# A change to a kernel

A Trainium2 kernel in raw Bass. Each change is traced through the code before it is run; then its result is given, and at the end why.

## The inputs

From the reference program:

~~~python
D_MODEL = 1024
BATCH = 1
SEQ = 256
DEPTH = 2
D_MIX = D_MODEL
D_POOL = D_MIX // 2
POOL_WINDOWS = (2, 4, 8, 16)
N_POOL_GROUPS = len(POOL_WINDOWS)
POOL_GROUP_DIM = D_POOL // N_POOL_GROUPS
D_ATTN = D_MIX - D_POOL
NA_HEAD_DIM = 32
NA_HEADS = D_ATTN // NA_HEAD_DIM
D_IN = D_POOL + 3 * D_ATTN
GRID_W = 64
NA_KH_MAX = 8
NA_KW = 16
D_FF = 4 * D_MODEL
N_EXPERTS = 8
TOP_K = 2
D_FF_EXPERT = (7 * D_MODEL) // 2
MOE_BLOCK = 256
RMS_EPS = 1e-6
N_DENSE = (DEPTH + 1) // 2
N_MOE = DEPTH // 2
kernel_name = 'hybrid_pool_natten_moe_encoder'
_drawn_inputs = setup_inputs
def setup_inputs(seed: int = 0) -> dict:
    key = jax.random.key(seed)
    ks = jax.random.split(key, 17)
    f32 = jnp.float32
    def nrm(k, shape, scale):
        return jax.random.normal(k, shape, f32) * scale
    def gain(k, shape):
        return 1.0 + 0.05 * jax.random.normal(k, shape, f32)
    return {
        'x': nrm(ks[0], (BATCH, SEQ, D_MODEL), 1.0),
        'mix_norm_pre': gain(ks[1], (DEPTH, D_MODEL)),
        'mix_norm_post': gain(ks[2], (DEPTH, D_MODEL)),
        'ffn_norm_pre': gain(ks[3], (DEPTH, D_MODEL)),
        'ffn_norm_post': gain(ks[4], (DEPTH, D_MODEL)),
        'w_in': nrm(ks[5], (DEPTH, D_MODEL, D_IN), D_MODEL ** -0.5),
        'pool_w': nrm(ks[6], (DEPTH, N_POOL_GROUPS, POOL_GROUP_DIM, POOL_GROUP_DIM), POOL_GROUP_DIM ** -0.5),
        'pool_scale': gain(ks[7], (DEPTH, D_POOL)),
        'na_rpb': nrm(ks[8], (DEPTH, NA_HEADS, 2 * NA_KH_MAX - 1, 2 * NA_KW - 1), 0.1),
        'w_out': nrm(ks[9], (DEPTH, D_MIX, D_MODEL), D_MIX ** -0.5),
        'dense_w_gate': nrm(ks[10], (N_DENSE, D_MODEL, D_FF), D_MODEL ** -0.5),
        'dense_w_up': nrm(ks[11], (N_DENSE, D_MODEL, D_FF), D_MODEL ** -0.5),
        'dense_w_down': nrm(ks[12], (N_DENSE, D_FF, D_MODEL), D_FF ** -0.5),
        'moe_router': nrm(ks[13], (N_MOE, D_MODEL, N_EXPERTS), D_MODEL ** -0.5),
        'moe_w_gate': nrm(ks[14], (N_MOE, N_EXPERTS, D_MODEL, D_FF_EXPERT), D_MODEL ** -0.5),
        'moe_w_up': nrm(ks[15], (N_MOE, N_EXPERTS, D_MODEL, D_FF_EXPERT), D_MODEL ** -0.5),
        'moe_w_down': nrm(ks[16], (N_MOE, N_EXPERTS, D_FF_EXPERT, D_MODEL), D_FF_EXPERT ** -0.5),
    }
def setup_inputs(seed=0):
    import zlib
    import numpy as np
    out = dict(_drawn_inputs(seed))
    spreads = {}
    factors = {}
    for name, (base, spread) in spreads.items():
        noise = np.random.default_rng([zlib.crc32(name.encode()), seed]).standard_normal(out[name].shape)
        drawn = base * np.exp(spread * noise) if base else spread * noise
        out[name] = __import__('jax').numpy.asarray(drawn.astype(out[name].dtype))
    for name, factor in factors.items():
        out[name] = (out[name] * factor).astype(out[name].dtype)
    return out
~~~

## The kernel

This version passes the check below. Parts that the changes do not touch are left out, as marked.

~~~python
from contextlib import ExitStack
import concourse.bass as bass
from concourse import mybir
from concourse.alu_op_type import AluOpType as ALU
ACT = mybir.ActivationFunctionType
AX = mybir.AxisListType
F32 = mybir.dt.float32
F32R = mybir.dt.float32r
I32 = mybir.dt.int32
P = 128
D = 1024
DT = D // P
S = 256
NT = S // P
DEPTH = 2
C4 = 512
C2 = 256
HEADS = 16
HD = 32
ROWS, COLS = 4, 64
QC = 32
WIN = 40
WIN0 = 24
KWIN = 16
RPB_H, RPB_R = 15 * 31, 31
RW = 3 * RPB_H + 3 * RPB_R + (WIN - 1) + 8 + 1
MASKED = -1e30
EPS = 1e-6
POOL_PAD = 8
FE = 3584
DBLOCKS = 4096 // C4
EBLOCKS = FE // C4
NE = 8
CAP = 80
EXTRA = 2 * S // (CAP + 1)
ITEMS = NE + EXTRA
GROUPS = 8
RING = 3
STAGE = 3
MIX_LOADS = 6
DENSE_LOADS = 3 * DBLOCKS
PER_ITEM = 3 * EBLOCKS
MOE0 = 2 * MIX_LOADS + DENSE_LOADS
assert PER_ITEM % RING == 0 and 2 * PER_ITEM % STAGE == 0 and 2 * MOE0 % STAGE == 0
def ffn_order(blocks):
    order = [("gate", 0), ("up", 0)]
    for b in range(1, blocks):
        order += [("gate", b), ("down", b - 1), ("up", b)]
    return order + [("down", blocks - 1)]
DENSE = ffn_order(DBLOCKS)
EXPERT = ffn_order(EBLOCKS)
EXPERT[-3:] = [EXPERT[-2], EXPERT[-3], EXPERT[-1]]
K_ID, K_TRI, K_ONE = 0, P, 2 * P
K_IOTA = 3 * P
K_MASK = K_IOTA + CAP
K_EDGE = K_MASK + 2 * WIN
K_LT = K_EDGE + 64
K_EPS = K_LT + 64
K_ALL = K_EPS + 1
def mixing_first_load(layer):
    return layer * (MIX_LOADS + DENSE_LOADS)
def hybrid_encoder(nc, x, mix_pre, mix_post, ffn_pre, ffn_post, w_in, pool_w, pool_scale, rpb,
                   w_out, d_gate, d_up, d_down, router, e_gate, e_up, e_down, consts, out):
    with ExitStack() as ctx:
        def sem(name):
            return ctx.enter_context(nc.semaphore(name))
# ... lines 67 to 79 left out
        ring = sb("ring", [P, RING, 8 * C4])
        w_hi = sb("w_hi", [P, STAGE, 8 * C2], F32R)
        w_lo = sb("w_lo", [P, STAGE, 8 * C2], F32R)
        h = sb("h", [P, NT, D])
        hs = sb("hs", [P, NT, D])
# ... lines 85 to 118 left out
        rwords = (sb("rwords_a", [P, RW], over="pt23"),
                  sb("rwords_b", [P, RW], over="ypT_lo"))
        win_c = sb("win_c", [P, S + 2 * POOL_PAD], over="qT")
        win_d = sb("win_d", [P, S + 2 * POOL_PAD], over="qT", skip=2048)
        lgT = sb("lgT", [NE, S], over="win_a")
        ypT_hi = sb("ypT_hi", [P, 4, S], F32R, over="kT")
# ... lines 125 to 146 left out
        before = cst[:, K_LT:K_LT + 64].rearrange("p (e f) -> p e f", e=NE)
        biasv = bias[:, :].rearrange("p (h b i j) -> p h b i j", h=HEADS, b=2, i=ROWS)
        def query_order(ap):
            v = ap.rearrange("p (r b c) -> p r b c", b=2, r=ROWS)
            a = [list(d) for d in v.ap]
            return bass.AP(v.tensor, v.offset + QC - 1, a[:-1] + [[-1, QC]])
        def token_order(ap):
            v = ap.rearrange("p (n c) -> p n c", c=QC)
            a = [list(d) for d in v.ap]
            return bass.AP(v.tensor, v.offset + QC - 1, a[:-1] + [[-1, QC]])
        def pt(k):
            t = pt01 if k < 2 else pt23
            return t[:, k % 2, :].rearrange("p (k m q) -> p k m q", k=2, m=4)
        def columns_half(ap, c):
            return ap.rearrange("p (t n) -> p t n", t=DT)[:, :, c * C2:(c + 1) * C2]
        def halves(seq, rows_first):
            out_ = []
            for c in range(2):
                n = 2 * seq + c
                src = ring[:, seq % RING, :]
                hi, lo = w_hi[:, n % STAGE, :], w_lo[:, n % STAGE, :]
                if rows_first:
                    out_.append((src[:, c * 8 * C2:(c + 1) * 8 * C2], hi, lo))
                else:
                    out_.append((columns_half(src, c), hi.rearrange("p (t n) -> p t n", t=DT),
                                 lo.rearrange("p (t n) -> p t n", t=DT)))
            return out_
        def rows_first(seq):
            j = seq % (MIX_LOADS + DENSE_LOADS)
            return 4 <= j < MIX_LOADS or (j >= MIX_LOADS and DENSE[j - MIX_LOADS][0] == "down")
        pa, pb, pc, pd = (ctx.enter_context(nc.psum_tensor(n, [P, 2 * C4], F32)) for n in ("pa", "pb", "pc", "pd"))
        w_landed = [sem(f"w_landed{i}") for i in range(RING)]
        hi_ready = sem("hi_ready")
        split_ready = sem("split_ready")
        half_done = sem("half_done")
        cst_landed = sem("cst_landed")
        x_landed = sem("x_landed")
        rows_landed = sem("rows_landed")
        poolw_landed = sem("poolw_landed")
        gpre_landed = sem("gpre_landed")
        gpost_landed = sem("gpost_landed")
        router_landed = sem("router_landed")
        rwords_landed = [[sem(f"rwords_landed{layer}_{i}") for i in range(2)] for layer in range(DEPTH)]
        bias_part = sem("bias_part")
        cols_tp = sem("cols_tp")
        cols_ready = sem("cols_ready")
        squares = sem("squares")
        rms_pre = sem("rms_pre")
        hs_ready = sem("hs_ready")
        hs_tp = sem("hs_tp")
        hT_hi_ready = sem("hT_hi_ready")
        hT_ready = sem("hT_ready")
        fill_act = sem("fill_act")
        fill_dve = sem("fill_dve")
        qk_done = sem("qk_done")
        scored = sem("scored")
        negmax_ready = sem("negmax_ready")
        exp_done = sem("exp_done")
        prob_ready = sem("prob_ready")
        tp0_done = sem("tp0_done")
        tp1_done = sem("tp1_done")
        pt_dve = sem("pt_dve")
        pt_act = sem("pt_act")
        pv_done = sem("pv_done")
        pool_step = sem("pool_step")
        delta_ready = sem("delta_ready")
        delta_dve_ready = sem("delta_dve_ready")
        pmix_done = sem("pmix_done")
        ypT_hi_ready = sem("ypT_hi_ready")
# ... lines 216 to 221 left out
        dve_step = sem("dve_step")
# ... lines 223 to 257 left out
        def load_rwords(eng, layer, quarter):
            n = 4 * layer + quarter
            first = layer * HEADS * RPB_H + 4 * quarter * RPB_H + 7 * RPB_R + RPB_R // 2 - 8
            if n >= 2:
                eng.wait_ge(bias_part, 2 * (n - 1))
            for r in range(ROWS):
                src = bass.AP(rpb.tensor, first - RPB_R * r - (QC - 1), [[1, QC], [1, RW]])
                eng.dma_start(rwords[n % 2][QC * r:QC * (r + 1), :], src).then_inc(
                    rwords_landed[layer][quarter % 2], 16)
        def window_delta(eng, link, layer, g, bufs):
            w = 2 << g
            src, n = uT[:, g, :], S + 2 * POOL_PAD
            for k in range(g + 1):
                n -= 1 << k
                dst = bufs[k % 2]
                link(eng.tensor_tensor(dst[:, 0:n], src[:, 0:n], src[:, (1 << k):(1 << k) + n], ALU.add))
                src = dst
            at = POOL_PAD - w // 2
            mean = src[:, at:at + S]
            link(eng.tensor_scalar(mean, mean, 1.0 / w, None, ALU.mult))
            ends = bass.AP(src, mean.offset, [list(mean.ap[0]), [S - 8, 2], [1, 8]])
            link(eng.tensor_tensor(ends, ends, edge[:, g], ALU.mult))
            return eng.tensor_tensor(delta[:, g, :], mean, uT[:, g, POOL_PAD:POOL_PAD + S], ALU.subtract)
        MH = 2 * MOE0
        PH = 2 * PER_ITEM
        block = ctx.enter_context(nc.Block())
        @block.sync
        def _(sp):
            sp.dma_start(h[:, :, :], x[0].rearrange("(t p) n -> p t n", p=P)).then_inc(x_landed, 16)
            sp.dma_start(cst[:, :], consts).then_inc(cst_landed, 16)
            def load(seq, src, tiles):
                if seq >= RING:
                    sp.wait_ge(split_ready, 2 * (seq - RING) + 2)
                dst = ring[:, seq % RING, :].rearrange("p (t n) -> p t n", t=tiles)
                sp.dma_start(dst, src).then_inc(w_landed[seq % RING], 16)
            def by_tile(w):
                return w.rearrange("(t p) n -> p t n", p=P)
            for layer in range(DEPTH):
                s0 = mixing_first_load(layer)
                wi, wo = by_tile(w_in[layer]), by_tile(w_out[layer])
                for j, c in enumerate((1, 2, 3, 0)):
                    load(s0 + j, wi[:, :, c * C4:(c + 1) * C4], DT)
                    if layer == 0:
                        load_rwords(sp, 0, j)
                load(s0 + 4, wo[:, 4:8, :], 4)
                load(s0 + 5, wo[:, 0:4, :], 4)
                if layer == 0:
                    for j, (what, b) in enumerate(DENSE):
                        cut = slice(b * C4, (b + 1) * C4)
                        if what == "down":
                            load(MIX_LOADS + j, by_tile(d_down[0, cut]), 4)
                        else:
                            w = d_gate if what == "gate" else d_up
                            load(MIX_LOADS + j, by_tile(w[0])[:, :, cut], DT)
            def load_item(i, expert):
                views = {n: w[0, bass.ds(expert, 1)].rearrange("e (t p) n -> p (e t) n", p=P)
                         for n, w in (("gate", e_gate), ("up", e_up), ("down", e_down))}
                for j, (what, b) in enumerate(EXPERT):
                    src = views[what]
                    src = src[:, 4 * b:4 * b + 4, :] if what == "down" else src[:, :, b * C4:(b + 1) * C4]
                    n = 4 if what == "down" else DT
                    sp.wait_ge(split_ready, i * PH + MH + 2 * (j - RING) + 2)
                    sp.dma_start(ring[:, (MOE0 + j) % RING, :].rearrange("p (t n) -> p t n", t=n), src).then_inc(
                        w_landed[(MOE0 + j) % RING], 16)
            with sp.Fori(0, NE) as e:
                load_item(e, e)
            sp.wait_ge(plan_ready, 1)
            extra = sp.value_load(plan[0:1, 7:8], min_val=0, max_val=EXTRA)
            with sp.Fori(0, EXTRA) as n:
                with sp.If(n < extra):
                    expert = sp.value_load(plan[0:1, bass.ds(n, 1)], min_val=0, max_val=NE - 1)
                    load_item(n + NE, expert)
            for t in range(NT):
                sp.wait_ge(h_ready, 2 * 3 + t + 1)
                sp.dma_start(out[0, t * P:(t + 1) * P, :], h[:, t, :]).then_inc(out_landed, 16)
            sp.wait_ge(out_landed, 16 * NT)
        @block.gpsimd
        def _(pool):
            steps = [0]
            def link(ins):
                steps[0] += 1
                ins.then_inc(pool_step, 1)
                pool.wait_ge(pool_step, steps[0])
            def load_gpre(n):
                src = (mix_pre if n % 2 == 0 else ffn_pre)[n // 2]
                if n:
                    pool.wait_ge(hs_ready, 2 * n)
                pool.dma_start(gpre[:, :], src.partition_broadcast(P)).then_inc(gpre_landed, 16)
            def load_gpost(n):
                src = (mix_post if n % 2 == 0 else ffn_post)[n // 2]
                if n:
                    pool.wait_ge(h_ready, 2 * n)
                pool.dma_start(gpost[:, :], src.partition_broadcast(P)).then_inc(gpost_landed, 16)
            def build_bias(layer):
                for quarter in range(4):
                    n = 4 * layer + quarter
                    pool.wait_ge(rwords_landed[layer][quarter % 2], 64 * (quarter // 2 + 1))
                    for b in range(2):
                        at = rwords[n % 2][:, 8 - 8 * b:]
                        words = bass.AP(at.tensor, at.offset,
                                        [list(at.ap[0]), [RPB_H, 4], [RPB_R, ROWS], [1, WIN]])
                        m = mask[:, b, :].unsqueeze(1).unsqueeze(1).broadcast_to([P, 4, ROWS, WIN])
                        pool.tensor_tensor(biasv[:, 4 * quarter:4 * quarter + 4, b], words, m, ALU.add).then_inc(
                            bias_part, 1)
                    if layer and quarter < 2:
                        load_rwords(pool, layer, quarter + 2)
            def window_means(layer):
                pool.wait_ge(fill_act, 4 * layer + 4)
                for g in range(2):
                    window_delta(pool, link, layer, g, (win_a, win_b)).then_inc(delta_ready, 1)
                    pool.wait_ge(delta_ready, 2 * layer + g + 1)
            def plan_items():
                def f(c, n):
                    return rt[:, c:c + n]
                def te(ap):
                    return ap.rearrange("p (t e) -> p t e", t=NT)
                gates, pos, cnt = f(80, 16), f(96, 16), f(112, 8)
                extras, base, inc, tmp8 = f(120, 8), f(128, 8), f(136, 8), f(216, 8)
                rho, slots, item, tmp = f(144, 16), f(160, 16), f(176, 16), f(192, 16)
                row = f(208, 8)
                big = f(256, 64).rearrange("p (e f) -> p e f", e=NE)
                def sum_last(dst, src, n):
                    while n > 2:
                        n //= 2
                        lo, hi = (src[..., 0:n], src[..., n:2 * n])
                        link(pool.tensor_tensor(lo, lo, hi, ALU.add))
                    link(pool.tensor_tensor(dst, src[..., 0:1], src[..., 1:2], ALU.add))
                pool.wait_ge(slots_ready, 1)
                link(pool.tensor_scalar(extras, cnt, CAP + 0.5, None, ALU.is_gt))
                link(pool.tensor_scalar(rho, pos, CAP - 0.5, None, ALU.is_gt))
                k = 2
                while k * CAP < S:
                    link(pool.tensor_scalar(tmp8, cnt, k * CAP + 0.5, None, ALU.is_gt))
                    link(pool.tensor_tensor(extras, extras, tmp8, ALU.add))
                    link(pool.tensor_scalar(tmp, pos, k * CAP - 0.5, None, ALU.is_gt))
                    link(pool.tensor_tensor(rho, rho, tmp, ALU.add))
                    k += 1
                link(pool.tensor_tensor(big, before, extras.unsqueeze(1).broadcast_to([P, NE, NE]), ALU.mult))
                sum_last(base.unsqueeze(2), big, NE)
                link(pool.tensor_tensor(inc, base, extras, ALU.add))
                link(pool.tensor_scalar(slots, rho, -float(CAP), 1.0, ALU.mult, ALU.add))
                link(pool.tensor_tensor(slots, slots, pos, ALU.add))
                link(pool.tensor_tensor(te(item), te(rho), base.unsqueeze(1).broadcast_to([P, NT, NE]), ALU.add))
                link(pool.tensor_scalar(tmp, rho, 0.5, None, ALU.is_gt))
                link(pool.tensor_tensor(item, item, tmp, ALU.mult))
                own = f(256, 16)
                for n in range(EXTRA):
                    for src, dst in ((slots, item_pos), (gates, item_gate)):
                        link(pool.tensor_scalar(own, item, float(n + 1), None, ALU.is_equal))
                        link(pool.tensor_tensor(own, own, src, ALU.mult))
                        sum_last(dst[:, :, NE + n:NE + n + 1], te(own), NE)
                    link(pool.tensor_scalar(tmp8, inc, n + 0.5, None, ALU.is_lt))
                    sum_last(row[:, n:n + 1], tmp8, NE)
                link(pool.tensor_scalar(item_pos[:, :, NE:ITEMS], item_pos[:, :, NE:ITEMS], -1.0, None, ALU.add))
                if EXTRA < 7:
                    link(pool.memset(row[:, EXTRA:7], 0.0))
                link(pool.tensor_scalar(row[:, 0:7], row[:, 0:7], float(NE - 1), None, ALU.min))
                link(pool.tensor_copy(row[:, 7:8], inc[:, 7:8]))
                for a, pad in ((item_pos, -1.0), (item_gate, 0.0)):
                    link(pool.memset(a[:, :, ITEMS], pad))
                pool.tensor_copy(plan[0:1, :], row[0:1, :]).then_inc(plan_ready, 1)
# ... lines 419 to 449 left out
        def _(pe):
            mm = pe.matmul
            def product(dst, still, moving, start, stop):
                mm(dst, still[0], moving[0], start=start, stop=False)
                mm(dst, still[0], moving[1], start=False, stop=False)
                return mm(dst, still[1], moving[0], start=False, stop=stop)
            def split_half(n, item=None):
                pe.wait_ge(split_ready, n + 1 if item is None else item * PH + n + 1)
                return w_hi[:, n % STAGE, :], w_lo[:, n % STAGE, :]
# ... lines 459 to 467 left out
            def mixing(layer):
                h0 = 2 * mixing_first_load(layer)
                def fill(f, part):
                    if part == 0 and f >= 2:
                        pe.wait_ge((fill_act, fill_dve)[f % 2], 4 * layer + f // 2)
                    parts = [w.rearrange("p (t n) -> p t n", t=DT) for w in split_half(h0 + f)]
                    dst = pc[:, (f % 2) * C4 + part * C2:(f % 2) * C4 + (part + 1) * C2]
                    for dt in range(DT):
                        tok = (hT_hi[:, dt, :], hT_lo[:, dt, :])
                        if f in (4, 5):
                            still = [a[:, part * P:(part + 1) * P] for a in tok]
                            moving = [w[:, dt, :] for w in parts]
                        else:
                            still = [w[:, dt, part * P:(part + 1) * P] for w in parts]
                            moving = tok
                        ins = product(dst, still, moving, dt == 0, dt == DT - 1)
                    if part == 1:
                        ins.then_inc(half_done, 1)
                def scores(g):
                    b, rho = g // 4, g % 4
                    if g == 0:
                        pe.wait_ge(fill_act, 4 * layer + 2)
                        pe.wait_ge(fill_dve, 4 * layer + 2)
                    else:
                        pe.wait_ge(scored, GROUPS * layer + g)
                    rows32 = slice(HD * rho, HD * (rho + 1))
                    for m in range(4):
                        q = qT[rows32, m, b * P:(b + 1) * P]
                        k = kT[rows32, m, :].rearrange("p (r c) -> p r c", r=ROWS)[:, :, WIN0 * b:WIN0 * b + WIN]
                        ins = mm(pa[:, m * 256:m * 256 + ROWS * WIN], q, k, start=True, stop=True)
                    ins.then_inc(qk_done, 1)
                def turn(g):
                    pe.wait_ge(prob_ready, GROUPS * layer + g + 1)
                    if g or layer:
                        pe.wait_ge(pt_dve, GROUPS * layer + g)
                        pe.wait_ge(pt_act, GROUPS * layer + g)
                    for kt in range(2):
                        for m in range(4):
                            ins = pe.transpose(pb[:, kt * C4 + m * P:kt * C4 + (m + 1) * P],
                                               prob[:, g % 2, m, 2 * kt:2 * kt + 2, :].rearrange("p i j -> p (i j)"),
                                               ident)
                        ins.then_inc((tp0_done, tp1_done)[kt], 1)
                def values(g):
                    b, rho = g // 4, g % 4
                    pe.wait_ge(pt_dve, GROUPS * layer + g + 1)
                    pe.wait_ge(pt_act, GROUPS * layer + g + 1)
                    if g == 0:
                        pe.wait_ge(fill_act, 4 * layer + 3)
                        pe.wait_ge(fill_dve, 4 * layer + 3)
                    for m in range(4):
                        c = (4 * m + rho) * HD
                        for kt in range(2):
                            ins = mm(pd[HD * rho:HD * (rho + 1), b * C4 + m * P:b * C4 + (m + 1) * P],
                                     vv[:, kt, c:c + HD], pt(g % 4)[:, kt, m, :], start=kt == 0, stop=kt == 1)
                    ins.then_inc(pv_done, 1)
                def project(half, src):
                    parts = [w.rearrange("p (t n) -> p t n", t=2) for w in split_half(h0 + 8 + half)]
                    def products(et, t):
                        e = 2 * (half % 2) + et
                        still = [a[:, e, t * P:(t + 1) * P] for a in src]
                        for j in range(2):
                            ins = product((pa, pb)[t][:, j * C4:(j + 1) * C4], still,
                                          [w[:, et, j * C4:(j + 1) * C4] for w in parts],
                                          half == 0 and et == 0, half == 3 and et == 1)
                        return ins
                    if half < 3:
                        for et in range(2):
                            for t in range(NT):
                                ins = products(et, t)
                    else:
                        products(0, 0)
                        products(1, 0).then_inc(tile0_done, 1)
                        products(0, 1)
                        ins = products(1, 1)
                    ins.then_inc(half_done, 1)
                for f in range(4):
                    fill(f, 0)
                    fill(f, 1)
                if layer == 0:
                    pe.wait_ge(rows_landed, 16)
                    pe.transpose(pb[:, 0:8], rows[:, :], ident[0:8, 0:8]).then_inc(cols_tp, 1)
                    pe.wait_ge(cols_ready, 1)
                for g in range(GROUPS):
                    scores(g)
                    fill(4 + g // 2, g % 2)
                    if g:
                        turn(g - 1)
                    if g == 4:
                        values(0)
                        values(1)
                    elif g == 5:
                        values(2)
                        values(3)
                    elif g > 5:
                        values(g - 2)
                turn(7)
                values(6)
                values(7)
                pe.wait_ge(yaT_ready, 2 * (layer + 1))
                project(0, (yaT_hi, yaT_lo))
                pe.wait_ge(poolw_landed, 16 * (layer + 1))
                pe.wait_ge(fill_act, 4 * layer + 4)
                pe.wait_ge(fill_dve, 4 * layer + 4)
                pe.wait_ge(delta_ready, 2 * (layer + 1))
                pe.wait_ge(delta_dve_ready, 2 * (layer + 1))
                for g in range(4):
                    ins = mm(pc[:, g * S:(g + 1) * S], poolw[:, g, :], delta[:, g, :], start=True, stop=True)
                ins.then_inc(pmix_done, 1)
                project(1, (yaT_hi, yaT_lo))
                pe.wait_ge(ypT_ready, layer + 1)
                project(2, (ypT_hi, ypT_lo))
                project(3, (ypT_hi, ypT_lo))
            def dense():
                h0 = 2 * MIX_LOADS
                for j, (what, b) in enumerate(DENSE):
                    for c in range(2):
                        parts = split_half(h0 + 2 * j + c)
                        if what == "down":
                            parts = [w.rearrange("p (t n) -> p t n", t=2) for w in parts]
                            pe.wait_ge(dhid_ready, 2 * b + c + 1)
                            for t in range(NT):
                                for f in range(2):
                                    still = [a[:, 2 * c + f, t * P:(t + 1) * P] for a in (dhid_hi, dhid_lo)]
                                    for n in range(2):
                                        ins = product((pa, pb)[t][:, n * C4:(n + 1) * C4], still,
                                                      [w[:, f, n * C4:(n + 1) * C4] for w in parts],
                                                      b == 0 and c == 0 and f == 0,
                                                      b == DBLOCKS - 1 and c == 1 and f == 1)
                                if (b, c, t) == (DBLOCKS - 1, 1, 0):
                                    ins.then_inc(tile0_done, 1)
                        else:
                            parts = [w.rearrange("p (t n) -> p t n", t=DT) for w in parts]
                            if b:
                                pe.wait_ge(dsilu_ready if what == "gate" else dprod_ready, 2 * (b - 1) + c + 1)
                            bank = (pc if what == "gate" else pd)[:, c * C4:(c + 1) * C4]
                            for f in range(2):
# ... lines 604 to 626 left out
            def gather(i):
                pe.wait_ge(pick_ready, i + 1)
                pe.wait_ge(facc_done, i * 4 + 4)
                for j in range(2):
                    for t in range(NT):
                        ins = mm(pa[0:CAP, j * C4:(j + 1) * C4], pick[:, t, :], hs[:, t, j * C4:(j + 1) * C4],
                                 start=t == 0, stop=t == NT - 1)
                ins.then_inc(gather_done, 1)
            def turn_tokens(i):
                pe.wait_ge(xnat_dve, i + 1)
                pe.wait_ge(xnat_act, i + 1)
                for dt in range(DT):
                    at = dt // 4 * C4 + dt % 4 * CAP
                    ins = pe.transpose(pa[:, at:at + CAP], xnat[0:CAP, dt * P:(dt + 1) * P], ident[0:CAP, 0:CAP])
                ins.then_inc(xT_tp, 1)
            def combine(i, t):
                if t == 0:
                    pe.wait_ge(ynat_dve, i + 1)
                    pe.wait_ge(ynat_act, i + 1)
                for j in range(2):
                    pe.wait_ge(facc_done, i * 4 + 4 + 2 * t + j - 1)
                    mm(pa[:, j * C4:(j + 1) * C4], spread[0:CAP, t * P:(t + 1) * P],
                       ynat[0:CAP, j * C4:(j + 1) * C4], start=True, stop=True).then_inc(comb_done, 1)
            def expert_pass(i):
# ... lines 651 to 659 left out
                for j, (what, b) in enumerate(EXPERT):
                    for c in range(2):
# ... lines 662 to 673 left out
                        else:
                            parts = [w.rearrange("p (t n) -> p t n", t=DT) for w in parts]
                            if b and c == 0:
                                pe.wait_ge(esilu_ready if what == "gate" else ehid_ready, i * EBLOCKS + b)
                            at = (0 if what == "gate" else C4) + c * C2
                            for dt in range(DT):
                                ins = product(pc[0:CAP, at:at + C2], (xT_hi[:, dt, :], xT_lo[:, dt, :]),
                                              [w[:, dt, :] for w in parts], dt == 0, dt == DT - 1)
                        ins.then_inc(half_done, 1)
# ... lines 683 to 693 left out
                        ins.then_inc(spread_tp, 1)
                    if (what, b) == ("down", 2):
                        gather(i + 1)
                    if (what, b) == ("down", 3):
                        turn_tokens(i + 1)
            pe.wait_ge(cst_landed, 16)
            transposes(0)
            mixing(0)
            transposes(1)
            dense()
            transposes(2)
            mixing(1)
            transposes(3)
            routing()
            gather(0)
            turn_tokens(0)
            with pe.Fori(0, NE) as i:
                expert_pass(i)
            extra = pe.value_load(plan[0:1, 7:8], min_val=0, max_val=EXTRA)
            with pe.Fori(0, EXTRA) as n:
                with pe.If(n < extra):
                    expert_pass(n + NE)
            for t in range(NT):
                combine(extra + NE, t)
        @block.scalar
        def _(act):
            counts = {"split": 0, "squares": 0}
            def split_to(n):
                while counts["split"] < n:
                    k = counts["split"]
                    seq, c = k // 2, k % 2
                    if c == 0:
                        act.wait_ge(w_landed[seq % RING], 16 * (seq // RING + 1))
                    if k >= STAGE:
                        act.wait_ge(half_done, k - STAGE + 1)
                    src, hi, _ = halves(seq, rows_first(seq))[c]
                    act.activation(hi, src, ACT.Copy).then_inc(hi_ready, 1)
                    counts["split"] += 1
            def rms(dst, src, c):
                counts["squares"] += 1
                s = st[:, c:c + 1]
                act.activation(dst, src, ACT.Square, accum_out=s).then_inc(squares, 1)
                act.wait_ge(squares, counts["squares"])
                return act.activation(s, s, ACT.Sqrt, scale=1.0 / D, bias=cst[:, K_EPS:K_EPS + 1])
            def pre_norm(n):
                for t in range(NT):
                    if n == 0:
                        act.wait_ge(x_landed, 16)
                    else:
                        act.wait_ge(h_ready, 2 * (n - 1) + t + 1)
                    rms(hs[:, t, :], h[:, t, :], 2 * n + t).then_inc(rms_pre, 1)
                for t in range(NT):
                    for k in range(2):
                        act.wait_ge(hs_tp, 4 * n + 2 * t + k + 1)
                        act.activation(hT_hi[:, 4 * k:4 * k + 4, t * P:(t + 1) * P],
                                       (pc, pd)[t][:, k * C4:(k + 1) * C4].rearrange("p (a n) -> p a n", a=4),
                                       ACT.Copy).then_inc(hT_hi_ready, 1)
            def post_norm(n, value):
                act.preload_act_table(ACT.Sqrt)
                for t in range(NT):
                    if n == 3:
                        act.wait_ge(facc_done, value + 2 * t + 2)
                    elif t == 0:
                        act.wait_ge(tile0_done, n + 1)
                    else:
                        act.wait_ge(half_done, value)
                    src = facc[:, t, :] if n == 3 else (pa, pb)[t][:, :]
                    rms(hs[:, t, :], src, 8 + 2 * n + t).then_inc(rms_post, 1)
            def mixing(layer):
                h0 = 2 * mixing_first_load(layer)
                def fill_q():
                    act.wait_ge(half_done, h0 + 1)
                    for m in range(2):
                        dst = qT[:, m, :].rearrange("p (b r c) -> p r b c", b=2, r=ROWS)
                        ins = act.activation(dst, query_order(pc[:, m * S:(m + 1) * S]), ACT.Copy, scale=HD ** -0.5)
                    ins.then_inc(fill_act, 1)
                def fill(f, dst):
                    act.wait_ge(half_done, h0 + f + 1)
                    act.activation(dst, pc[:, 0:C4].rearrange("p (a n) -> p a n", a=2), ACT.Copy).then_inc(fill_act, 1)
                def exps(g):
                    b = g // 4
                    act.wait_ge(negmax_ready, GROUPS * layer + g + 1)
                    for m in range(4):
                        p = prob[:, g % 2, m, :, WIN0 * b:WIN0 * b + WIN]
                        ins = act.activation(p, p, ACT.Exp, bias=negmax[:, g % 2, m:m + 1],
                                             accum_out=sums[:, g % 2, m:m + 1])
                    ins.then_inc(exp_done, 1)
                def probs_out(g):
                    act.wait_ge(tp1_done, GROUPS * layer + g + 1)
                    if g >= 4:
                        act.wait_ge(pv_done, GROUPS * layer + g - 3)
                    act.activation(pt(g % 4)[:, 1], pb[:, C4:2 * C4].rearrange("p (m q) -> p m q", m=4),
                                   ACT.Copy).then_inc(pt_act, 1)
                act.preload_act_table(ACT.Exp)
                split_to(h0 + 3)
                fill_q()
                split_to(h0 + 5)
                fill(2, kT[:, 0:2, :])
                split_to(h0 + 6)
                for g in range(GROUPS):
                    exps(g)
                    if g:
                        probs_out(g - 1)
                    if g == 1:
                        fill(4, vv[:, :, 0:C2])
                    if g == 5:
                        fill(6, uT[:, 0:2, POOL_PAD:POOL_PAD + S])
                    if g % 2:
                        split_to(h0 + 7 + g // 2)
                probs_out(7)
                for b in range(2):
                    if b:
                        split_to(h0 + 11)
                    act.wait_ge(pv_done, GROUPS * layer + 4 * (b + 1))
                    dst = yaT_hi[:, :, :].rearrange("p e (r c) -> p (e r) c", r=ROWS)[:, :, QC * b:QC * (b + 1)]
                    act.activation(dst, token_order(pd[:, b * C4:(b + 1) * C4]), ACT.Copy).then_inc(yaT_hi_ready, 1)
                if layer:
                    act.wait_ge(router_landed, 16)
                    act.activation(router_hi[:, :, :], router_sb[:, :, :], ACT.Copy).then_inc(router_hi_ready, 1)
                else:
                    act.wait_ge(cols_ready, 1)
                act.wait_ge(pmix_done, layer + 1)
                for g in range(4):
                    c = 4 * layer + g
                    ins = act.activation(ypT_hi[:, g, :], pc[:, g * S:(g + 1) * S], ACT.Copy, scale=cols[:, c:c + 1])
                ins.then_inc(ypT_hi_ready, 1)
                split_to(h0 + 14 if layer == 0 else h0 + 12)
            def dense():
                h0 = 2 * MIX_LOADS
                for j, (what, b) in enumerate(DENSE):
                    for c in range(2):
                        k = h0 + 2 * j + c
                        split_to(k + 3)
                        if what == "gate":
                            act.wait_ge(half_done, k + 1)
                            if b:
                                act.wait_ge(dhid_ready, 2 * (b - 1) + c + 1)
                            act.activation(dsilu[:, c, :], pc[:, c * C4:(c + 1) * C4], ACT.Silu).then_inc(
                                dsilu_ready, 1)
                        elif what == "up":
                            act.wait_ge(dprod_ready, 2 * b + c + 1)
                            act.activation(dhid_hi[:, 2 * c:2 * c + 2, :],
                                           dsilu[:, c, :].rearrange("p (f n) -> p f n", f=2), ACT.Copy).then_inc(
                                dhid_hi_ready, 1)
            def expert_split(i, k):
                seq, c = MOE0 + k // 2, k % 2
                if c == 0:
                    act.wait_ge(w_landed[seq % RING], i * (16 * PER_ITEM // RING) + 16 * (seq // RING + 1))
                act.wait_ge(half_done, i * PH + MH + k - STAGE + 1)
                src, hi, _ = halves(seq, EXPERT[k // 2][0] == "down")[c]
                act.activation(hi, src, ACT.Copy).then_inc(hi_ready, 1)
            def tokens_in(i):
                act.wait_ge(half_done, i * PH + MH - 4)
                act.wait_ge(xT_tp, i + 1)
                act.activation(xT_hi[:, :, :].rearrange("p (b t) n -> p b (t n)", b=2),
                               pa[:, :].rearrange("p (b n) -> p b n", b=2)[:, :, 0:4 * CAP], ACT.Copy).then_inc(
                    xT_hi_ready, 1)
            def tokens_gathered(i):
                act.wait_ge(gather_done, i + 1)
                act.activation(xnat[0:CAP, C4:2 * C4], pa[0:CAP, C4:2 * C4], ACT.Copy).then_inc(xnat_act, 1)
            def expert_pass(i, first, last):
                ahead = [first]
                def split_until(k):
                    while ahead[0] < min(k, last):
                        if ahead[0] < PH:
                            expert_split(i, ahead[0])
                        else:
                            expert_split(i + 1, ahead[0] - PH)
                        ahead[0] += 1
                def hidden_turned(b):
                    act.wait_ge(eT_tp, i * EBLOCKS + b + 1)
                    act.activation(eT_hi[:, b % 2].rearrange("p f n -> p (f n)"), pb[:, 0:4 * CAP],
                                   ACT.Copy).then_inc(eT_hi_ready, 1)
# ... lines 867 to 920 left out
        def _(dve):
            counts = {"step": 0, "split": 0}
            def link(ins):
                counts["step"] += 1
                ins.then_inc(dve_step, 1)
                dve.wait_ge(dve_step, counts["step"])
            def split_to(n):
                while counts["split"] < n:
                    k = counts["split"]
                    dve.wait_ge(hi_ready, k + 1)
                    src, hi, lo = halves(k // 2, rows_first(k // 2))[k % 2]
                    dve.tensor_tensor(lo, src, hi.bitcast(F32), ALU.subtract).then_inc(split_ready, 1)
                    counts["split"] += 1
            def rms_inverse(c):
                link(dve.reciprocal(st[:, c:c + 1], st[:, c:c + 1]))
# ... lines 936 to 958 left out
            def mixing(layer):
                h0 = 2 * mixing_first_load(layer)
                def fill_q():
                    dve.wait_ge(half_done, h0 + 2)
                    for m in range(2, 4):
                        dst = qT[:, m, :].rearrange("p (b r c) -> p r b c", b=2, r=ROWS)
                        ins = dve.tensor_scalar(dst, query_order(pc[:, m * S:(m + 1) * S]), HD ** -0.5, None, ALU.mult)
                    ins.then_inc(fill_dve, 1)
                def fill(f, dst):
                    dve.wait_ge(half_done, h0 + f + 1)
                    dve.tensor_copy(dst, pc[:, C4:2 * C4].rearrange("p (a n) -> p a n", a=2)).then_inc(fill_dve, 1)
                def add_bias(g):
                    b, rho = g // 4, g % 4
                    if g == 0:
                        dve.wait_ge(bias_part, 8 * (layer + 1))
                    if g >= 2:
                        dve.wait_ge(tp1_done, GROUPS * layer + g - 1)
                    if g % 4 < 2:
                        c = WIN if b == 0 else 0
                        dve.memset(prob[:, g % 2, :, :, c:c + COLS - WIN].rearrange("p m i j -> p (m i) j"), 0.0)
                    dve.wait_ge(qk_done, GROUPS * layer + g + 1)
                    win = prob[:, g % 2, :, :, WIN0 * b:WIN0 * b + WIN]
                    sc = pa[:, :].rearrange("p (m n) -> p m n", m=4)[:, :, 0:ROWS * WIN].rearrange(
                        "p m (i j) -> p m i j", i=ROWS)
                    bs = bias[:, :].rearrange("p (m r b i j) -> p m r b i j", m=4, r=4, b=2, i=ROWS)[:, :, rho, b]
                    dve.tensor_tensor(win, sc, bs, ALU.add).then_inc(scored, 1)
                    dve.wait_ge(scored, GROUPS * layer + g + 1)
                    nm = negmax[:, g % 2, :]
                    link(dve.tensor_reduce(nm, win, AX.XY, ALU.max))
                    dve.tensor_scalar(nm, nm, -1.0, None, ALU.mult).then_inc(negmax_ready, 1)
                def normalise(g):
                    win = prob[:, g % 2, :, :, WIN0 * (g // 4):WIN0 * (g // 4) + WIN]
                    r = rinv[:, g % 2, :]
                    dve.wait_ge(exp_done, GROUPS * layer + g + 1)
                    link(dve.reciprocal(r, sums[:, g % 2, :]))
                    for m in range(4):
                        ins = dve.tensor_scalar(win[:, m], win[:, m], r[:, m:m + 1], None, ALU.mult)
                    ins.then_inc(prob_ready, 1)
                def probs_out(g):
                    dve.wait_ge(tp0_done, GROUPS * layer + g + 1)
                    if g >= 4:
                        dve.wait_ge(pv_done, GROUPS * layer + g - 3)
                    dve.tensor_copy(pt(g % 4)[:, 0], pb[:, 0:C4].rearrange("p (m q) -> p m q", m=4)).then_inc(
                        pt_dve, 1)
                split_to(h0 + 4)
                fill_q()
                split_to(h0 + 6)
                fill(3, kT[:, 2:4, :])
                if layer == 0:
                    dve.wait_ge(cols_tp, 1)
                    dve.tensor_copy(cols[:, :], pb[:, 0:8]).then_inc(cols_ready, 1)
                for g in range(GROUPS):
                    if g:
                        normalise(g - 1)
                    add_bias(g)
                    if g:
                        probs_out(g - 1)
                    if g == 3:
                        fill(5, vv[:, :, C2:C4])
                    if g == 7:
                        fill(7, uT[:, 2:4, POOL_PAD:POOL_PAD + S])
                    if g % 2:
                        split_to(h0 + 7 + g // 2)
                normalise(7)
                probs_out(7)
                for b in range(2):
                    if b:
                        window_delta(dve, link, layer, 3, (win_c, win_d)).then_inc(delta_dve_ready, 1)
                        dve.wait_ge(delta_dve_ready, 2 * layer + 1)
                        window_delta(dve, link, layer, 2, (win_c, win_d)).then_inc(delta_dve_ready, 1)
                    dve.wait_ge(yaT_hi_ready, 2 * layer + b + 1)
                    cut = [a[:, :, :].rearrange("p e (r c) -> p (e r) c", r=ROWS)[:, :, QC * b:QC * (b + 1)]
                           for a in (yaT_lo, yaT_hi)]
                    dve.tensor_tensor(cut[0], token_order(pd[:, b * C4:(b + 1) * C4]), cut[1].bitcast(F32),
                                      ALU.subtract).then_inc(yaT_ready, 1)
                split_to(h0 + 11)
                if layer:
                    dve.wait_ge(router_hi_ready, 1)
                    dve.tensor_tensor(router_lo[:, :, :], router_sb[:, :, :], router_hi[:, :, :].bitcast(F32),
                                      ALU.subtract).then_inc(router_ready, 1)
                dve.wait_ge(ypT_hi_ready, layer + 1)
                for g in range(4):
                    c = 4 * layer + g
                    ins = dve.scalar_tensor_tensor(out=ypT_lo[:, g, :], in0=pc[:, g * S:(g + 1) * S],
                                                   scalar=cols[:, c:c + 1], in1=ypT_hi[:, g, :].bitcast(F32),
                                                   op0=ALU.mult, op1=ALU.subtract)
                ins.then_inc(ypT_ready, 1)
                split_to(h0 + 14 if layer == 0 else h0 + 12)
            def dense():
                h0 = 2 * MIX_LOADS
                for j, (what, b) in enumerate(DENSE):
                    for c in range(2):
                        k = h0 + 2 * j + c
                        split_to(k + 3)
                        if what == "up":
                            dve.wait_ge(half_done, k + 1)
                            dve.wait_ge(dsilu_ready, 2 * b + c + 1)
                            buf = dsilu[:, c, :]
                            dve.tensor_tensor(buf, buf, pd[:, c * C4:(c + 1) * C4], ALU.mult).then_inc(dprod_ready, 1)
                            dve.wait_ge(dhid_hi_ready, 2 * b + c + 1)
                            dve.tensor_tensor(dhid_lo[:, 2 * c:2 * c + 2, :], buf.rearrange("p (f n) -> p f n", f=2),
# ... lines 1060 to 1062 left out
                def f(c, n):
                    return rt[:, c:c + n]
                def te(ap):
                    return ap.rearrange("p (t e) -> p t e", t=NT)
# ... lines 1067 to 1105 left out
            def expert_split(i, k):
                seq, c = MOE0 + k // 2, k % 2
                dve.wait_ge(hi_ready, i * PH + MH + k + 1)
                src, hi, lo = halves(seq, EXPERT[k // 2][0] == "down")[c]
                dve.tensor_tensor(lo, src, hi.bitcast(F32), ALU.subtract).then_inc(split_ready, 1)
            def make_picks(i):
# ... lines 1112 to 1120 left out
            def tokens_gathered(i):
                dve.wait_ge(gather_done, i + 1)
                dve.tensor_copy(xnat[0:CAP, 0:C4], pa[0:CAP, 0:C4]).then_inc(xnat_dve, 1)
            def tokens_in(i):
                dve.wait_ge(xT_hi_ready, i + 1)
                dve.tensor_tensor(xT_lo[:, :, :].rearrange("p (b t) n -> p b (t n)", b=2),
                                  pa[:, :].rearrange("p (b n) -> p b n", b=2)[:, :, 0:4 * CAP],
                                  xT_hi[:, :, :].rearrange("p (b t) n -> p b (t n)", b=2).bitcast(F32),
                                  ALU.subtract).then_inc(xT_ready, 1)
            def combined(i, t):
                for j in range(2):
                    q = facc[:, t, j * C4:(j + 1) * C4]
                    dve.wait_ge(comb_done, i * 4 + 2 * t + j + 1)
                    dve.wait_ge(facc_done, i * 4 + 2 * t + j + 1)
                    dve.tensor_tensor(q, q, pa[:, j * C4:(j + 1) * C4], ALU.add).then_inc(facc_done, 1)
            def expert_pass(i, first, last):
                ahead = [first]
                def split_until(k):
                    while ahead[0] < min(k, last):
                        if ahead[0] < PH:
                            expert_split(i, ahead[0])
                        else:
                            expert_split(i + 1, ahead[0] - PH)
                        ahead[0] += 1
                def hidden_turned(b):
                    dve.wait_ge(eT_hi_ready, i * EBLOCKS + b + 1)
                    dve.tensor_tensor(eT_lo[:, b % 2].rearrange("p f n -> p (f n)"), pb[:, 0:4 * CAP],
                                      eT_hi[:, b % 2].rearrange("p f n -> p (f n)").bitcast(F32),
                                      ALU.subtract).then_inc(eT_ready, 1)
# ... lines 1150 to 1203 left out
_INS = ['x', 'mix_norm_pre', 'mix_norm_post', 'ffn_norm_pre', 'ffn_norm_post', 'w_in', 'pool_w', 'pool_scale',
# ... lines 1205 to 1228 left out
def kernel(**inputs):
# ... lines 1230 to 1234 left out
    for name in _INS:
        a = np.ascontiguousarray(inputs[name])
        arrays[f"in_{name}"] = a
        args.append(nc.dram_tensor(f"in_{name}", a.shape, mybir.dt.from_np(a.dtype), kind="ExternalInput").ap())
    consts = shape_constants()
    arrays["in_consts"] = consts
    args.append(nc.dram_tensor("in_consts", consts.shape, F32, kind="ExternalInput").ap())
    args.append(nc.dram_tensor("out", (1, S, D), F32, kind="ExternalOutput").ap())
# ... lines 1243 to 1246 left out
~~~

## The check

Each version is built for the chip and then run in the instruction-level simulator with its race detector on. The run must end, and the outputs must be finite and agree with the reference within bounds. A version can fail by a data race, a semaphore race, a deadlock, NaN or inf, wrong values, a read of memory that it has not written, or a refusal by the build. The simulator fills memory that was never written with NaN and refuses most reads of bytes that still belong to an earlier tile.

## Change 1, to the kernel above

~~~diff
--- before.py
+++ after.py
@@ -175,6 +175,7 @@
             j = seq % (MIX_LOADS + DENSE_LOADS)
             return 4 <= j < MIX_LOADS or (j >= MIX_LOADS and DENSE[j - MIX_LOADS][0] == "down")
         pa, pb, pc, pd = (ctx.enter_context(nc.psum_tensor(n, [P, 2 * C4], F32)) for n in ("pa", "pb", "pc", "pd"))
+        half_landed = sem("half_landed")
         w_landed = [sem(f"w_landed{i}") for i in range(RING)]
         hi_ready = sem("hi_ready")
         split_ready = sem("split_ready")
@@ -289,6 +290,9 @@
                 if seq >= RING:
                     sp.wait_ge(split_ready, 2 * (seq - RING) + 2)
                 dst = ring[:, seq % RING, :].rearrange("p (t n) -> p t n", t=tiles)
+                if seq == 0:
+                    sp.dma_start(dst[:, :, 0:C2], src[:, :, 0:C2]).then_inc(half_landed, 16)
+                    dst, src = dst[:, :, C2:C4], src[:, :, C2:C4]
                 sp.dma_start(dst, src).then_inc(w_landed[seq % RING], 16)
             def by_tile(w):
                 return w.rearrange("(t p) n -> p t n", p=P)
@@ -363,9 +367,11 @@
                         load_rwords(pool, layer, quarter + 2)
             def window_means(layer):
                 pool.wait_ge(fill_act, 4 * layer + 4)
-                for g in range(2):
+                for g in range(3):
+                    if g == 2:
+                        pool.wait_ge(fill_dve, 4 * layer + 4)
                     window_delta(pool, link, layer, g, (win_a, win_b)).then_inc(delta_ready, 1)
-                    pool.wait_ge(delta_ready, 2 * layer + g + 1)
+                    pool.wait_ge(delta_ready, 3 * layer + g + 1)
             def plan_items():
                 def f(c, n):
                     return rt[:, c:c + n]
@@ -549,9 +555,9 @@
                     pe.wait_ge(cols_ready, 1)
                 for g in range(GROUPS):
                     scores(g)
-                    fill(4 + g // 2, g % 2)
                     if g:
                         turn(g - 1)
+                    fill(4 + g // 2, g % 2)
                     if g == 4:
                         values(0)
                         values(1)
@@ -568,8 +574,8 @@
                 pe.wait_ge(poolw_landed, 16 * (layer + 1))
                 pe.wait_ge(fill_act, 4 * layer + 4)
                 pe.wait_ge(fill_dve, 4 * layer + 4)
-                pe.wait_ge(delta_ready, 2 * (layer + 1))
-                pe.wait_ge(delta_dve_ready, 2 * (layer + 1))
+                pe.wait_ge(delta_ready, 3 * (layer + 1))
+                pe.wait_ge(delta_dve_ready, layer + 1)
                 for g in range(4):
                     ins = mm(pc[:, g * S:(g + 1) * S], poolw[:, g, :], delta[:, g, :], start=True, stop=True)
                 ins.then_inc(pmix_done, 1)
@@ -722,7 +728,9 @@
                 while counts["split"] < n:
                     k = counts["split"]
                     seq, c = k // 2, k % 2
-                    if c == 0:
+                    if k == 0:
+                        act.wait_ge(half_landed, 16)
+                    elif c == 0 or k == 1:
                         act.wait_ge(w_landed[seq % RING], 16 * (seq // RING + 1))
                     if k >= STAGE:
                         act.wait_ge(half_done, k - STAGE + 1)
@@ -1008,24 +1016,20 @@
                     dve.wait_ge(cols_tp, 1)
                     dve.tensor_copy(cols[:, :], pb[:, 0:8]).then_inc(cols_ready, 1)
                 for g in range(GROUPS):
-                    if g:
-                        normalise(g - 1)
                     add_bias(g)
                     if g:
                         probs_out(g - 1)
+                    normalise(g)
                     if g == 3:
                         fill(5, vv[:, :, C2:C4])
                     if g == 7:
                         fill(7, uT[:, 2:4, POOL_PAD:POOL_PAD + S])
                     if g % 2:
                         split_to(h0 + 7 + g // 2)
-                normalise(7)
                 probs_out(7)
                 for b in range(2):
                     if b:
                         window_delta(dve, link, layer, 3, (win_c, win_d)).then_inc(delta_dve_ready, 1)
-                        dve.wait_ge(delta_dve_ready, 2 * layer + 1)
-                        window_delta(dve, link, layer, 2, (win_c, win_d)).then_inc(delta_dve_ready, 1)
                     dve.wait_ge(yaT_hi_ready, 2 * layer + b + 1)
                     cut = [a[:, :, :].rearrange("p e (r c) -> p (e r) c", r=ROWS)[:, :, QC * b:QC * (b + 1)]
                            for a in (yaT_lo, yaT_hi)]
~~~

### Trace

1. Hunks in order.
 - New semaphore `half_landed`.
 - `load`: seq 0 becomes two DMAs, columns 0:256 on `half_landed` and columns 256:512 on `w_landed[0]`.
 - Pool `window_means`: three groups; g=2 first waits on `fill_dve`. `delta_ready` counts 3 per layer. Touches `win_a`, `win_b`, `uT`, `delta`.
 - PE: `fill(4 + g // 2, g % 2)` moves behind `turn(g - 1)`.
 - PE: thresholds become `3 * (layer + 1)` and `layer + 1`.
 - ACT `split_to`: k=0 waits on `half_landed`, k=1 on `w_landed[0]`.
 - DVE: `normalise(g)` moves into trip g, after `probs_out(g - 1)` and before the fills. The trailing `normalise(7)` goes, and so does the g=2 window with its wait.

2. Split load. `columns_half(src, 0)` is columns 0:256, exactly what the first DMA lands. ACT k=0 waits for 16 on `half_landed`; k=1 waits for 16 on `w_landed[0]`, which only the second DMA raises before seq 3. DVE reads both through `hi_ready`. Seq 3 reuses slot 0 after `split_ready` 2, which follows both halves. In layer 1 the first seq is 30, so the branch runs once, and its `w_landed[0]` target is 16·11 as before. This closes.

3. Pool window g=2. w=8, and n goes 271, 269, 265 through `win_a`, `win_b`, `win_a`. `at` is 4, so `mean` is columns 4:260, inside the 265 written. The group's `uT` rows come from DVE `fill(7, uT[:, 2:4, ...])`, and `pool.wait_ge(fill_dve, 4 * layer + 4)` covers that write. Each op but the last is linked. The `delta_ready` wait of 3·layer+g+1 gives 1, 2, 3 and then 4, 5, 6. PE waits for 3 and 6, so `delta[:, 2]` is complete before pmix. DVE's count is 1 per layer, and PE waits for 1 and 2. The pads and the home of `win_a` are in left-out lines, but groups 0 and 1 already use the same tensors. No fault is visible here.

4. Could the new loop order deadlock? Trip 0: DVE `add_bias(0)`, then `normalise(0)` waits for `exps(0)`, which needs `negmax_ready` 1, already issued. Trip 1: PE `scores(1)` needs `scored` 1; `turn(0)` needs `prob_ready` 1, raised in trip 0; `probs_out(0)` then gets `tp0_done` 1. ACT runs `exps(1)` before its own `probs_out(0)`, so `normalise(1)` gets `exp_done` 2. Trip 3: `fill(5)` needs `half_done` h0+6, which PE raises in `fill(5,1)` after `turn(2)`; that needs `prob_ready` 3 and `pt_dve`, `pt_act` 2, all earlier. Trip 4: `fill(6,0)` needs `fill_act` 3 (ACT trip 1) and `split_ready` h0+7 (DVE trip 1). Trip 5: `probs_out(4)` needs `pv_done` 1 from `values(0)` in PE trip 4. Trip 7: `fill(7)` needs `half_done` h0+8, raised by PE `fill(7,1)` after `turn(6)`, which needs `prob_ready` 7. No cycle appears.

5. Buffers of parity g%2. `add_bias(g)` rewrites `prob` after `tp1_done` of `turn(g-2)`. `negmax` and `sums` of g-2 were consumed before `normalise(g-2)` finished its `exp_done` wait and its linked reciprocal. PE's bank `pb` is still guarded by `pt_dve`/`pt_act`. `pc` is guarded inside `fill`. These close.

6. What waits went with the moved `normalise(7)`? Its body contains `link(dve.reciprocal(r, sums[:, g % 2, :]))`, a DVE wait on a DVE completion. Formerly the order was `fill(7)`, `split_to(h0+10)`, `normalise(7)` with that link, `probs_out(7)`, and later `window_delta(dve, link, layer, 3, ...)`. The engine's queue is in order, so the wait for a reciprocal behind `fill(7)` also placed that fill in the past. Now `normalise(7)` stands before `fill(7)`.

7. The first window op for g=3 reads `uT[:, 3, ...]`, whose 256 interior columns `fill(7)` wrote. Does any other wait between them cover that write?
 - `split_to(h0+10)` waits for `hi_ready` h0+10. ACT's split h0+9 waits for `half_done` h0+7; the load it reads (seq s0+4), awaited by split h0+8, waited for `split_ready` h0+4. None follows `fill(7)`.
 - `probs_out(7)` waits for `tp0_done` 8 (layer 0). PE `turn(7)` waits for `prob_ready` 8, now raised before `fill(7)`, and `pt_dve` 7, raised by `probs_out(6)`, also before. Its `pv_done` 4 needs `pt_dve` 4 and `fill_dve` 3, but not `fill_dve` 4.
 - b=0 waits for `yaT_hi_ready` 1. ACT raised it after `pv_done` 4 and its own `probs_out(7)`, neither of which needs `fill_dve` 4.
 - `fill_dve` 4 is awaited by Pool and by PE before pmix, but neither feeds back to DVE before the window: the b=1 wait on `yaT_hi_ready` stands after `window_delta`.
 - The `link` inside `window_delta` waits after its first op, too late for that op's read.

8. Is the DVE's own order enough? The Trainium skill's VectorE page warns that the flush between ops does not make a same-engine read-after-write safe without a semaphore. It also measures that one intervening DVE op removes the staleness, and here a split subtract, `probs_out(7)` and the b=0 subtract intervene. Values would therefore likely be right on silicon. The check, however, asks what is ordered, and the kernel orders its other such pairs by waits, for example `dve.wait_ge(scored, ...)` before the reduce. A detector that counts semaphores would see an unordered write and read of `uT[:, 3]`. One that accepts intervening ops would pass it.

9. Remaining removal: the dropped `delta_dve_ready` wait protected reuse of `win_c`/`win_d` by the second DVE window, and that window is gone. The qT overlay is written after `qk_done` of group 7, awaited in `add_bias(7)`. This closes.

10. Weighing: the split load, Pool window, counts and order of waits hold. One fault stands: `fill(7)` to the DVE window of group 3 has lost the completion wait that `normalise(7)` supplied, on every schedule and first in layer 0. The forecast is a data race on `uT`, with doubt over how strictly same-engine order is judged.

Verdict before the run: it fails with a data race (chance of passing: 33 in 100).

### Result

The version failed with a data race.

~~~text
RaceCondition: Single-core race (core 0)
READ(uT_66) without proper synchronization with prior op WRITE(uT_66) which is DVE instruction #98, but this READ is only synchronized with DVE instructions through #97.
Prior Instruction I-8175 : DVE TensorCopy wait:S[half_done]>=8 out=[dt.float32@uT_66_set+552:[[1088, 128], [272, 2], [1, 256]]] in=[dt.float32@pc_set+512:[[1024, 128], [1, 512]]]  update:S[fill_dve]++1
Current Instruction I-8183 : DVE TensorTensor out=[dt.float32@win_c_88_set:[[272, 128], [1, 271]]] in=[dt.float32@uT_66_set+816:[[1088, 128], [1, 271]], dt.float32@uT_66_set+817:[[1088, 128], [1, 271]]] op=AluOpType.add  update:S[dve_step]++1
~~~

## Trying a fix

Step 7 found this. The prior I-8175 is `fill(7)`, whose `fill_dve` increment DVE never awaits; the current I-8183 is group 3's first window op, reading at `uT` offset 816, row 3. Its coverage ends at #97, one short of the copy, #98.

~~~diff
--- before.py
+++ after.py
@@ -1030,4 +1030,5 @@
                 for b in range(2):
                     if b:
+                        dve.wait_ge(fill_dve, 4 * layer + 4)
                         window_delta(dve, link, layer, 3, (win_c, win_d)).then_inc(delta_dve_ready, 1)
                     dve.wait_ge(yaT_hi_ready, 2 * layer + b + 1)
~~~

DVE raises `fill_dve` four times a layer: `fill_q`, `fill(3)`, `fill(5)` and `fill(7)`. The targets 4 and 8 therefore name `fill(7)` itself, already issued, so the wait cannot deadlock, and later increments follow it. The message stops in layer 0, so later orderings are untried. The remaining risk is a left-out user of `delta_ready`, `delta_dve_ready` or the space of `win_a`; the printed users agree. Chance of passing: 88 in 100.

The patched version passed the check.

The pass confirms that the added wait orders `fill(7)` before the first window op in both layers, and the check found no second fault; the patched version was not run on a chip. The patch cures the fault: it waits on the completion of that very copy. No part of the change is given up. The same wait directly behind `fill(7)` would name the same completion; it was not tried.

## Why change 1 failed

The deciding rule is the message's: DVE queue order alone does not count as synchronisation. On the DVE, a read must follow a wait or an explicit drain that covers the completion of the write. Before the change, the reciprocal's `link` in `normalise(7)` stood behind the fill and supplied such a wait without being meant for it. The wait for `tp0_done` in `probs_out(7)` covered the fill too, because `turn(7)` waits for the `prob_ready` increment of `normalise(7)`, which then stood behind the fill. The move took away both.

On a chip (not run), harm is unlikely. The VectorE page demands more than the flush for a read-after-write, but measures that one intervening DVE op removes the staleness. Three intervene here: a split subtract, `probs_out(7)` and the first `yaT` subtract.

The trace in hindsight. The forecast was right. Steps 6 and 7 decided it, and they hold: they name the moved `normalise(7)` link and rule out the later waits. Step 8 left open whether the check accepts intervening ops as order; the result settles that it does not, for this pair. Step 3 rests partly on left-out lines for the pads and the home of `win_a`; the patched version keeps the Pool window with three groups and passes.

To carry over. When a block that holds a completion wait, or raises a count that a later wait depends on, is moved ahead of another write on its engine, check which later wait, if any, still covers that write before its first same-engine read.
